# A change to a kernel

A Trainium2 kernel in Tile. Each change is traced through the code before it is run; then its result is given, and at the end why.

## The inputs

From the reference program:

~~~python
D_MODEL = 2048
BATCH = 1
SEQ = 256
DEPTH = 2
N_A_LAYERS = DEPTH // 2
N_B_LAYERS = DEPTH - N_A_LAYERS
MEM_LEN = 256
MEM_HEADS = 4
MEM_HEAD_DIM = 128
MEM_WIDTH = MEM_HEADS * MEM_HEAD_DIM
MIX_WIDTH = D_MODEL
POOL_WIDTH = MIX_WIDTH - MEM_WIDTH
POOL_WINDOWS = (2, 4, 8, 16)
N_POOL_GROUPS = len(POOL_WINDOWS)
POOL_GROUP = POOL_WIDTH // N_POOL_GROUPS
DIFF_HEAD_DIM = 64
DIFF_V_DIM = 2 * DIFF_HEAD_DIM
DIFF_HEADS = POOL_WIDTH // DIFF_V_DIM
DIFF_QK_WIDTH = DIFF_HEADS * DIFF_HEAD_DIM
DIFF_V_WIDTH = DIFF_HEADS * DIFF_V_DIM
KV_WIDTH = 2 * DIFF_QK_WIDTH + DIFF_V_WIDTH
ROPE_THETA = 500000.0
ROPE_DIM = DIFF_HEAD_DIM // 4
D_FF = 4 * D_MODEL
Q_BLOCK = 128
EPS = 1e-6
NEG_INF = -1e30
kernel_name = 'yoco_pool_diffattn_memory_hybrid'
_drawn_inputs = setup_inputs
def setup_inputs(seed: int = 0) -> dict:
    key = jax.random.key(seed)
    ks = jax.random.split(key, 20)
    f32 = jnp.float32
    def nrm(k, shape, scale):
        return jax.random.normal(k, shape, f32) * scale
    def gain(k, shape, noise=0.02):
        return 1.0 + noise * jax.random.normal(k, shape, f32)
    return {
        'x': nrm(ks[0], (BATCH, SEQ, D_MODEL), 1.0),
        'mem': nrm(ks[1], (BATCH, MEM_LEN, D_MODEL), 1.0),
        'mix_norm': gain(ks[2], (DEPTH, D_MODEL)),
        'w_in': nrm(ks[3], (DEPTH, D_MODEL, MIX_WIDTH), D_MODEL ** -0.5),
        'w_out': nrm(ks[4], (DEPTH, MIX_WIDTH, D_MODEL), 0.5 * MIX_WIDTH ** -0.5),
        'mem_norm': gain(ks[5], (DEPTH, D_MODEL)),
        'w_mem_kv': nrm(ks[6], (DEPTH, D_MODEL, 2 * MEM_WIDTH), D_MODEL ** -0.5),
        'mem_q_norm': gain(ks[7], (DEPTH, MEM_HEAD_DIM)),
        'mem_k_norm': gain(ks[8], (DEPTH, MEM_HEAD_DIM)),
        'ffn_norm': gain(ks[9], (DEPTH, D_MODEL)),
        'w_ff1': nrm(ks[10], (DEPTH, D_MODEL, D_FF), D_MODEL ** -0.5),
        'w_ff2': nrm(ks[11], (DEPTH, D_FF, D_MODEL), 0.5 * D_FF ** -0.5),
        'pool_w': nrm(ks[12], (N_A_LAYERS, N_POOL_GROUPS, POOL_GROUP, POOL_GROUP), POOL_GROUP ** -0.5),
        'pool_scale': gain(ks[13], (N_A_LAYERS, POOL_WIDTH), 0.1),
        'kv_norm': gain(ks[14], (D_MODEL,)),
        'w_kv': nrm(ks[15], (D_MODEL, KV_WIDTH), D_MODEL ** -0.5),
        'k_norm': gain(ks[16], (DIFF_HEAD_DIM,)),
        'q_norm': gain(ks[17], (N_B_LAYERS, DIFF_HEAD_DIM)),
        'diff_lambda': nrm(ks[18], (N_B_LAYERS, 4, DIFF_HEAD_DIM), 0.1),
        'subln_norm': gain(ks[19], (N_B_LAYERS, DIFF_V_DIM)),
    }
def setup_inputs(seed=0):
    import zlib
    import numpy as np
    out = dict(_drawn_inputs(seed))
    spreads = {}
    factors = {'mix_norm': 6.318,
     'mem_norm': 8.0,
     'mem_q_norm': 8.0,
     'mem_k_norm': 8.0,
     'ffn_norm': 3.539,
     'kv_norm': 8.0,
     'k_norm': 8.0,
     'q_norm': 8.0,
     'subln_norm': 8.0}
    for name, (base, spread) in spreads.items():
        noise = np.random.default_rng([zlib.crc32(name.encode()), seed]).standard_normal(out[name].shape)
        drawn = base * np.exp(spread * noise) if base else spread * noise
        out[name] = __import__('jax').numpy.asarray(drawn.astype(out[name].dtype))
    for name, factor in factors.items():
        out[name] = (out[name] * factor).astype(out[name].dtype)
    return out
~~~

## The kernel

This version passes the check below. Parts that the changes do not touch are left out, as marked.

~~~python
import math
from contextlib import ExitStack
import numpy as np
import concourse.bass as bass
import concourse.tile as tile
from concourse import mybir
from concourse._compat import with_exitstack
F32 = mybir.dt.float32
F32R = mybir.dt.float32r
BF16 = mybir.dt.bfloat16
AF = mybir.ActivationFunctionType
ALU = mybir.AluOpType
AX = mybir.AxisListType
PSUM = bass.MemoryType.PSUM
P = 128
T = 256
NK = 16
HEADS = 12
EPS = 1e-6
LAM_INIT = 0.8 - 0.6 * math.exp(-0.3)
NH = 725
NBLK = 5796
# ... lines 23 to 32 stand in the diff
    AHEAD = 4
    def __init__(self, nc, wst, wpool):
        self.nc, self.wst, self.wpool = nc, wst, wpool
        self.order = []
        self.pos = 0
        self.loaded = 0
        self.raw = {}
        self.split = {}
        self.done = 0
    def load(self, upto):
        while self.loaded < min(upto, NH):
            h = self.loaded
            n = min(1024, (NBLK - 8 * h) * P)
            t = self.wpool.tile([P, 1024], F32, tag="raw", bufs=3, name=f"raw{h}")
# ... lines 47 to 50 left out
            self.raw[h] = t
            self.loaded += 1
    def fill(self, q):
        nq = NBLK // 4
        while self.done < min(q + 1 + self.AHEAD, nq):
            i = self.done
            self.load(i // 2 + 3)
            src = self.raw[i // 2][:, (i % 2) * 512 : (i % 2) * 512 + 512]
            hi = self.wpool.tile([P, 512], F32R, tag="hi", bufs=5, name=f"hi{i}")
            lo = self.wpool.tile([P, 512], F32R, tag="lo", bufs=5, name=f"lo{i}")
            self.nc.scalar.copy(hi, src)
            self.nc.vector.tensor_sub(lo, src, hi.bitcast(F32))
            self.split[i] = (hi, lo)
            if i % 2:
                del self.raw[i // 2]
            self.done += 1
    def block(self, what):
        q, j = divmod(self.pos, 4)
        self.fill(q)
        self.order.append(what)
        self.pos += 1
        hi, lo = self.split[q]
        s = slice(j * P, j * P + P)
        if j == 3:
            del self.split[q]
        return hi[:, s], lo[:, s]
    def wide(self, what):
# ... lines 78 to 80 left out
        self.order.append(what)
# ... lines 82 to 84 left out
def trunk(ctx: ExitStack, tc: tile.TileContext, xT, memT, par, lam, cst, wst, yT):
    nc = tc.nc
    cp = ctx.enter_context(tc.tile_pool(name="cp", bufs=1))
    sp = ctx.enter_context(tc.tile_pool(name="sp", bufs=1))
    wp = ctx.enter_context(tc.tile_pool(name="wp", bufs=1))
    tp = ctx.enter_context(tc.tile_pool(name="tp", bufs=1))
# ... lines 91 to 96 stand in the diff
        pend.setdefault(now[0] + d, []).append(fn)
    def tick():
        now[0] += 1
        for fn in pend.pop(now[0], []):
            fn()
# ... lines 102 to 108 stand in the diff
    def stt(out, a, s, b, op0, op1, **kw):
        nc.vector.scalar_tensor_tensor(out=out, in0=a, scalar=s, in1=b, op0=op0, op1=op1, **kw)
    param = cp.tile([P, NPAR], F32, name="param")
    const = cp.tile([P, NCST], F32, name="const")
    lamt = cp.tile([P, NLAM], F32, name="lamt")
    memraw = sp.tile([P, NK, T], F32, tag="S1", name="memraw")
    resid = cp.tile([P, NK, T], F32, name="resid")
    nc.sync.dma_start(param, par)
# ... lines 117 to 121 left out
    feed.load(1)
    load_mem(1, 2)
    feed.load(2)
    load_mem(3, 2)
    feed.load(3)
    nc.sync.dma_start(const, cst)
# ... lines 128 to 144 stand in the diff
        l = vt("rs_l")
        nc.scalar.activation(l, mean, AF.Ln, bias=eps)
        h = vt("rs_h")
        nc.scalar.activation(h, l, AF.Exp, bias=lnc, scale=-0.5)
        t = vt("rs_t")
        nc.scalar.activation(t, h, AF.Square)
        t2 = vt("rs_t2")
        stt(t2, mean, EPS, t, ALU.add, ALU.mult)
# ... lines 153 to 159 stand in the diff
        nc.vector.tensor_mul(w[3], w[2], v)
        stt(out, w[3], 3.0 * CN * CN, w[1], ALU.subtract, ALU.mult, reverse0=True)
    def stat(name):
        return pp.tile([P, T], F32, tag="st", bufs=1, name=name)
    def split_gain(dst, src, g):
        nc.scalar.activation(dst[:, 0:T], src, AF.Copy, scale=g)
        stt(dst[:, T : 2 * T], src, g, dst[:, 0:T].bitcast(F32), ALU.mult, ALU.subtract)
    def split_plain(dst, src):
        nc.scalar.copy(dst[:, 0:T], src)
        nc.vector.tensor_sub(dst[:, T : 2 * T], src, dst[:, 0:T].bitcast(F32))
    def a_part(ps, w, l, n, ks, xs, first=True, last=True):
        for i, k in enumerate(ks):
            hi, lo = feed.block((w, l, k, n, 1))
            nc.tensor.matmul(ps, hi, xs[:, k, :], start=first and i == 0, stop=False)
            nc.tensor.matmul(
                ps[:, T : 2 * T], lo, xs[:, k, 0:T], start=False, stop=last and i == len(ks) - 1
            )
            if feed.pos % 4 == 0:
                tick()
    def c_tile(ps, w, l, n, ks, xs):
        for i, k in enumerate(ks):
            hi, lo = feed.block((w, l, k, n, 1))
            nc.tensor.matmul(ps[:, 0:T], hi, xs[:, k, 0:T], start=i == 0, stop=False)
            nc.tensor.matmul(ps[:, 0:T], hi, xs[:, k, T : 2 * T], start=False, stop=False)
            nc.tensor.matmul(ps[:, 0:T], lo, xs[:, k, 0:T], start=False, stop=i == len(ks) - 1)
            if feed.pos % 4 == 0:
                tick()
    def wide_step(ps, what, xs, k):
        hi, lo = feed.wide(what)
        for t in range(2):
            xh = xs[:, k, t * P : t * P + P]
            xl = xs[:, k, T + t * P : T + t * P + P]
            nc.tensor.matmul(ps[t], xl, hi, start=k == 0, stop=False)
            nc.tensor.matmul(ps[t], xh, hi, start=False, stop=False)
            nc.tensor.matmul(ps[t], xh, lo, start=False, stop=k == NK - 1)
        tick()
    def b_tile(ps, w, l, c, xs):
        for k in range(NK):
            wide_step(ps, (w, l, k, c, 4), xs, k)
    def rstd_from(name):
        st = stat("st_" + name)
        nc.tensor.matmul(st, ones_d, acc[name], start=True, stop=True)
# ... lines 202 to 227 stand in the diff
        nc.scalar.activation(q, src, AF.Copy, scale=gq)
        nc.scalar.activation(sq, src, AF.Square)
        y = tp.tile([P, 2], F32, tag="m2", bufs=12, name="mq_y")
        def stats():
# ... lines 232 to 238 stand in the diff
            nc.vector.tensor_mul(v2, st[:, 0:4].rearrange("p (a b) -> p a b", b=2)[:, :, 0], cols[1])
            nc.vector.tensor_scalar_add(v2, v2, EPS)
            rsqrt_cols(y, v2)
            nc.vector.tensor_mul(y, y, cols[0])
        def scores():
            s = pp.tile([P, 2, T], F32, tag="s", bufs=2, name="ms")
            for t in range(2):
                nc.tensor.matmul(s[:, t, :], q[:, t * P : t * P + P], k, start=True, stop=True)
            m = tp.tile([P, 2], F32, tag="m2", bufs=12, name="mm_max")
            nc.vector.tensor_reduce(out=m, in_=s, axis=AX.X, op=ALU.max, negate=True)
            nc.vector.tensor_mul(m, m, y)
            z = tp.tile([P, 2], F32, tag="m2", bufs=12, name="mm_sum")
            for t in range(2):
                nc.scalar.activation(
                    e[:, t, :], s[:, t, :], AF.Exp, bias=m[:, t : t + 1], scale=y[:, t : t + 1],
                    accum_out=z[:, t : t + 1],
                )
            zr = tp.tile([P, 2], F32, tag="m2", bufs=12, name="mm_rec")
# ... lines 257 to 259 left out
        def turn():
            t4 = pp.tile([P, 2, T], F32, tag="t", bufs=1, name="mt")
            for mb in range(2):
                for t in range(2):
                    nc.tensor.transpose(
                        t4[:, mb, t * P : t * P + P], e[:, t, mb * P : mb * P + P], ident
                    )
            nc.scalar.copy(pT, t4)
        def pv():
            o = pp.tile([P, T], F32, tag="o", bufs=1, name="mo")
            for mb in range(2):
                nc.tensor.matmul(o, v(mb), pT[:, mb, :], start=mb == 0, stop=mb == 1)
            nc.scalar.copy(out[:, 0:T], o)
            nc.vector.tensor_sub(out[:, T : 2 * T], o, out[:, 0:T].bitcast(F32))
        at(2, stats)
        at(3, scores)
        at(7, turn)
        at(9, pv)
    def mem_gain(l):
# ... lines 279 to 291 stand in the diff
            nc.gpsimd.tensor_mul(sq, src, src)
        nc.gpsimd.tensor_add(acc[key], acc[key], sq)
    def resid_add(ps, n):
        nc.vector.tensor_add(resid[:, n, :], resid[:, n, :], ps[:, 0:T])
        nc.vector.tensor_add(resid[:, n, :], resid[:, n, :], ps[:, T : 2 * T])
    def resid_done(n, splits):
        for dst, g in splits:
            split_gain(dst[:, n, :], resid[:, n, :], gcol(g + n))
        add_square("x", resid[:, n, :], n == 0)
    def ffn(l, xs, sz, last):
        zs = {}
        r = [None]
        def up(q):
            z = sp.tile([P, NK, 512], F32R, tag=sz[q % 2], name=f"z{l}_{q}")
            zs[q] = z
            for i in range(NK):
                ps = mmt("ff1")
                a_part(ps, "w_ff1", l, q * NK + i, range(NK), xs)
                if r[0] is None:
                    r[0] = rstd_from("x")
                c = vt("ff_c")
                nc.scalar.copy(c, ps[:, T : 2 * T])
                y = vt("ff_y")
                nc.vector.tensor_add(y, ps[:, 0:T], c)
                stt(y, y, 0.0, r[0], ALU.max, ALU.mult)
                z2 = vt("ff_z2")
                nc.scalar.activation(z2, y, AF.Square)
                nc.scalar.copy(z[:, i, 0:T], z2)
                nc.vector.tensor_sub(z[:, i, T : 2 * T], z2, z[:, i, 0:T].bitcast(F32))
        def down(q, done):
            z = zs.pop(q)
            for n in range(NK):
                ps = mmt("ff2")
                end = l == 1 and q == 3 and n == NK - 1
                for i in range(NK):
                    hi, lo = feed.block(("w_ff2", l, q * NK + i, n, 1))
                    a, b = i == 0, i == NK - 1
# ... lines 329 to 332 left out
                    else:
                        nc.tensor.matmul(ps, hi, z[:, i, :], start=a, stop=False)
                        nc.tensor.matmul(ps[:, T : 2 * T], lo, z[:, i, 0:T], start=False, stop=b)
                    if feed.pos % 4 == 0:
                        tick()
# ... lines 338 to 357 left out
    mk = big[:, 3264:4288].rearrange("p (h t) -> p h t", h=4)
# ... lines 359 to 364 left out
    mv = cp.tile([P, 2, 512], F32, name="mv")
    mems = sp.tile([P, NK, 512], F32R, tag="S0", name="mems0")
    xs = sp.tile([P, NK, 512], F32R, tag="S2", name="xs0")
    def mem_chunk(k):
        split_gain(mems[:, k, :], memraw[:, k, :], gcol(G_MEM + k))
        add_square("mem", memraw[:, k, :], k == 0)
    def x_chunk(k):
# ... lines 372 to 379 stand in the diff
        if k % 2 == 0 and k + 5 < NK:
            load_mem(k + 5, min(2, NK - k - 5))
        if k % 2 == 0:
# ... lines 383 to 410 stand in the diff
        mem_head(
            ps[:, 0:T], mqg0, x_c, mk[:, h, :], lambda mb, h=h: mv[:, mb, h * P : h * P + P],
            ebuf[h % 2], pTb, cat[:, 12 + h, :],
        )
    pooled = sp.tile([P, 12, 512], F32R, tag="S1", name="pooled")
    def group_u(g):
        up = ups[g % 2]
        for c in range(3):
            ps = mmt("u")
            c_tile(ps, "w_in", 0, 3 * g + c, range(NK), xs)
            nc.vector.tensor_mul(up[:, c, 16:], ps[:, 0:T], x_r[0])
# ... lines 422 to 424 left out
        for i in range(g + 1):
            d = 1 << i
            lo = 2 * d - 1
            nxt = sbs[i % 2]
            steps.append((nxt[:, :, lo:], cur[:, :, lo:], cur[:, :, lo - d : 272 - d]))
            cur = nxt
        for i, (o, a, b) in enumerate(steps):
            at(i + 1, lambda o=o, a=a, b=b: nc.vector.tensor_add(o, a, b))
        res = sbs[(g + 1) % 2][:, :, 16:]
        def mean():
            stt(res, cur[:, :, 16:], 1.0 / w, up[:, :, 16:], ALU.mult, ALU.subtract)
            inv = const[:, C_INV : C_INV + w].unsqueeze(1).to_broadcast([P, 3, w])
            nc.vector.tensor_mul(res[:, :, 0:w], cur[:, :, 16 : 16 + w], inv)
            nc.vector.tensor_sub(res[:, :, 0:w], res[:, :, 0:w], up[:, :, 16 : 16 + w])
        at(g + 2, mean)
        for c in range(3):
            at(g + 3 + c, lambda c=c: split_plain(pooled[:, 3 * g + c, :], res[:, c, :]))
    def group_w(g):
        for n in range(3):
            ps = pp.tile([P, 512], F32, tag="s", bufs=2, name="pw")
            for i in range(3):
                hi, lo = feed.block(("pool_w", g, i, n, 1))
                x_i = pooled[:, 3 * g + i, :]
                nc.tensor.matmul(ps[:, 0:T], hi, x_i[:, 0:T], start=i == 0, stop=False)
                nc.tensor.matmul(ps[:, 0:T], hi, x_i[:, T : 2 * T], start=False, stop=False)
                nc.tensor.matmul(ps[:, 0:T], lo, x_i[:, 0:T], start=False, stop=i == 2)
                if feed.pos % 4 == 0:
                    tick()
            split_gain(cat[:, 3 * g + n, :], ps[:, 0:T], gcol(G_PS + 3 * g + n))
    def out_tiles(l, cat, ks, lead, fx, between):
        first = [mmt("wo") for _ in range(3)]
        for n in range(3):
            a_part(first[n], "w_out", l, n, ks[:lead], cat, last=False)
        between()
        for n in range(NK):
            if n < 3:
                ps = first[n]
                a_part(ps, "w_out", l, n, ks[lead:], cat, first=False)
            else:
                ps = mmt("wo")
                a_part(ps, "w_out", l, n, ks, cat)
            resid_add(ps, n)
            resid_done(n, [(fx, G_FFN + 16 * l)])
    group_u(3)
    group_u(2)
    group_w(3)
    group_u(1)
    group_w(2)
    group_u(0)
    group_w(1)
    def last_group():
        group_w(0)
        flush()
    fx = sp.tile([P, NK, 512], F32R, tag="S2", name="fx0")
    order0 = [9, 10, 11, 6, 7, 8, 3, 4, 5, 12, 13, 14, 15, 0, 1, 2]
    out_tiles(0, cat, order0, 13, fx, last_group)
    down = ffn(0, fx, ("S1", "S0"), False)
    x_kv = sp.tile([P, NK, 512], F32R, tag="S2", name="x_kv")
    x_mx = sp.tile([P, NK, 512], F32R, tag="S1", name="x_mx")
    down(lambda n: resid_done(n, [(x_kv, G_KV), (x_mx, G_MIX + 16)]))
# ... lines 485 to 520 stand in the diff
        nc.sync.dma_start(t, memT[:, 4 * p : 4 * p + 4, :])
        for k in range(4):
            at(
                6 + 2 * k,
                lambda k=k: split_gain(mems1[:, 4 * p + k, :], t[:, k, :], gcol(G_MEM + 16 + 4 * p + k)),
# ... lines 526 to 542 stand in the diff
                vv[:, t, 512 * c : 512 * c + 512], ps[t], AF.Copy, scale=c1[0][:, t : t + 1]
            )
# ... lines 545 to 566 stand in the diff
        lt = vt("lt")
        nc.vector.tensor_mul(lt[:, 0:64], lp[:, 2 * i, :], lp[:, 2 * i + 1, :])
        nc.vector.tensor_reduce(out=ld[:, i : i + 1], in_=lt[:, 0:64], axis=AX.X, op=ALU.add)
    le = tp.tile([P, 2], F32, tag="m2", bufs=12, name="le")
    nc.scalar.activation(le, ld, AF.Exp)
    nlam = cp.tile([P, 1], F32, name="nlam")
    nc.vector.tensor_sub(nlam, le[:, 1:2], le[:, 0:1])
# ... lines 574 to 623 stand in the diff
            for m, q in enumerate((q1, q2)):
                kk = kT[hh : hh + 64, 6 * m + j, :]
                nc.tensor.matmul(s1[:, m, :], q[hh : hh + 64, P:T], kk, start=True, stop=False)
                nc.tensor.matmul(s1[:, m, P:T], idb, mkb, start=False, stop=True)
            for m, q in enumerate((q1, q2)):
                kk = kT[hh : hh + 64, 6 * m + j, 0:P]
                nc.tensor.matmul(s0[:, m, :], q[hh : hh + 64, 0:P], kk, start=True, stop=False)
                nc.tensor.matmul(s0[:, m, :], idb, mkb, start=False, stop=True)
            mx = tp.tile([P, 4], F32, tag="m4", bufs=6, name="mx")
            z = tp.tile([P, 4], F32, tag="m4", bufs=6, name="z")
            for i, t, s, e in ((0, 1, s1, e1), (2, 0, s0, e0)):
                mi = mx[:, i : i + 2]
                nc.vector.tensor_reduce(out=mi, in_=s, axis=AX.X, op=ALU.max, negate=True)
                nc.vector.tensor_mul(mi, mi, yh[:, t, :])
                for m in range(2):
                    nc.scalar.activation(
                        e[:, m, :], s[:, m, :], AF.Exp, bias=mx[:, i + m : i + m + 1],
                        scale=yh[:, t, m : m + 1], accum_out=z[:, i + m : i + m + 1],
                    )
            zr = tp.tile([P, 4], F32, tag="m4", bufs=6, name="zr")
            nc.vector.reciprocal(zr, z)
            zl = tp.tile([P, 2], F32, tag="m2", bufs=12, name="zl")
            nc.vector.tensor_scalar_mul(zl, zr.rearrange("p (i m) -> p i m", m=2)[:, :, 1], nlam)
            for i, e, dst in ((0, e1, a[:, P : P + T]), (1, e0, a[:, 0:P])):
                nc.vector.tensor_scalar_mul(e[:, 1, :], e[:, 1, :], zl[:, i : i + 1])
                stt(dst, e[:, 0, :], zr[:, 2 * i : 2 * i + 1], e[:, 1, :], ALU.mult, ALU.add)
        def turn():
            t3 = pp.tile([P, 384], F32, tag="t", bufs=1, name="dt")
            for i in range(3):
                nc.tensor.transpose(t3[:, i * P : i * P + P], a[:, i * P : i * P + P], ident)
            nc.scalar.copy(aT, t3)
        def pv():
            o = pp.tile([P, 2, P], F32, tag="o", bufs=1, name="do")
            hs = slice(h * P, h * P + P)
# ... lines 658 to 660 left out
            osb = tp.tile([P, 2, P], F32, tag="osb", bufs=2, name="osb")
            nc.vector.tensor_copy(osb, o)
            ss = tp.tile([P, 2], F32, tag="m2", bufs=12, name="o_ss")
            junk = vt("o_sq")
            for t in range(2):
                nc.scalar.activation(
                    junk[:, t * P : t * P + P], osb[:, t, :], AF.Square, accum_out=ss[:, t : t + 1]
                )
            v = tp.tile([P, 2], F32, tag="m2", bufs=12, name="o_v")
            nc.vector.tensor_scalar(
                out=v, in0=ss, scalar1=1.0 / P, scalar2=EPS, op0=ALU.mult, op1=ALU.add
            )
            yo = tp.tile([P, 2], F32, tag="m2", bufs=12, name="o_y")
            rsqrt_cols(yo, v)
            for t in range(2):
                nc.vector.tensor_scalar_mul(osb[:, t, :], osb[:, t, :], yo[:, t : t + 1])
            def back():
                f = pp.tile([P, T], F32, tag="st", bufs=1, name="o_t")
                for t in range(2):
                    nc.tensor.transpose(f[:, t * P : t * P + P], osb[:, t, :], ident)
                split_gain(cat1[:, h, :], f, gsub)
            at(4, back)
# ... lines 683 to 703 stand in the diff
        mem_head(
            ps[:, 0:T], mqg1, c1, mk1[:, h, :], lambda mb, h=h: mv1[:, mb, h * P : h * P + P],
            em1[h % 2], pT1, cat1[:, 12 + h, :],
        )
    fx1 = sp.tile([P, NK, 512], F32R, tag="S1", name="fx1")
    out_tiles(1, cat1, list(range(NK)), 12, fx1, flush)
    down = ffn(1, fx1, ("S2", "S0"), True)
    def store(n):
        queue = nc.sync if n >= 13 else nc.gpsimd
        queue.dma_start(yT[:, n, :], resid[:, n, :])
    down(store)
    assert feed.pos == NBLK, feed.pos
    return feed.order
def _constants():
    c = np.zeros((P, NCST), np.float32)
    c[:, C_ID : C_ID + P] = np.eye(P)
    c[:, C_MASK : C_MASK + P] = np.where(np.arange(P)[None, :] > np.arange(P)[:, None], -1e30, 0.0)
# ... lines 721 to 733 stand in the diff
    p = np.zeros((P, NPAR), np.float32)
    for l in range(2):
        p[:, G_MIX + 16 * l : G_MIX + 16 * l + 16] = a["mix_norm"][l].reshape(16, P).T
        p[:, G_MEM + 16 * l : G_MEM + 16 * l + 16] = a["mem_norm"][l].reshape(16, P).T
        p[:, G_FFN + 16 * l : G_FFN + 16 * l + 16] = a["ffn_norm"][l].reshape(16, P).T
        p[:, G_MQ + l] = a["mem_q_norm"][l]
# ... lines 740 to 751 stand in the diff
    import concourse.bacc as _bacc
    from concourse.bass_utils import run_bass_kernel_spmd as _run
    a = {k: np.asarray(v) for k, v in inputs.items()}
    def chunks(v):
        return np.ascontiguousarray(v.reshape(T, NK, P).transpose(2, 1, 0))
    arrays = {
        "in_x": chunks(a["x"][0]),
        "in_mem": chunks(a["mem"][0]),
        "in_par": _params(a),
        "in_lam": np.ascontiguousarray(np.broadcast_to(a["diff_lambda"][0].reshape(1, NLAM), (P, NLAM))),
# ... lines 762 to 764 left out
    args = [
        nc.dram_tensor(n, v.shape, mybir.dt.from_np(v.dtype), kind="ExternalInput").ap()
        for n, v in arrays.items()
    ]
    args.append(nc.dram_tensor("in_w", (NH, P, 1024), F32, kind="ExternalInput").ap())
    args.append(nc.dram_tensor("out_y", (P, NK, T), F32, kind="ExternalOutput").ap())
    with tile.TileContext(nc) as tc:
        order = trunk(tc, *args)
    w = np.zeros((NH, P, 1024), np.float32)
# ... lines 774 to 784 stand in the diff
    y = r.results[0]["out_y"]
    return np.ascontiguousarray(y.transpose(2, 1, 0)).reshape(1, T, NK * P)
~~~

## The check

Each version is built for the chip and then run in the instruction-level simulator with its race detector on. The run must end, and the outputs must be finite and agree with the reference within bounds. A version can fail by a data race, a semaphore race, a deadlock, NaN or inf, wrong values, a read of memory that it has not written, or a refusal by the build. The simulator fills memory that was never written with NaN and refuses most reads of bytes that still belong to an earlier tile. Tile gives a tile its slot at its first write; tiles of one tag take their slots in the order in which the code first writes them, while other ready work may be reordered; a deadlock over slots is found when the kernel is built. The race detector takes semaphore waits and drains, with what follows from them, as order. Queue order serves between TensorE's matmuls and transposes, except in the row-tile case below; on another engine it does not order a compute instruction's write after an earlier compute instruction's read, whatever the distance. It also counts as data races, when nothing orders them, two engines on one PSUM bank and 32-partition quadrant, reads included; two matmuls from different row tiles of one tiling mode into one bank and quadrant; and two Pool instructions in which different Q7 cores both read or both write the same 16 partitions, the cores being counted from each operand's start partition. A wait on an engine's compute instruction covers its earlier compute instructions. Most reads of SBUF or PSUM bytes last written under another tensor's name are refused, padding included.

## Change 1, to the kernel above

~~~diff
--- before.py
+++ after.py
@@ -23,10 +23,11 @@
 CN = 0.5 ** (1.0 / 3.0)
 LNC = math.log(CN)
 G_MIX, G_MEM, G_FFN, G_KV = 0, 32, 64, 96
-G_PS, G_MQ, G_MK, G_QN, G_KN, G_SUB = 112, 124, 126, 128, 130, 132
-NPAR = 133
-C_ID, C_MASK, C_COS, C_SIN, C_INV = 0, 128, 256, 512, 768
-NCST = 784
+G_PS, G_MQ, G_MK, G_QN, G_KN, G_SUB = 112, 124, 126, 128, 129, 130
+G_QR, G_KR = 131, 163
+NPAR = 195
+C_ID, C_MASK, C_COS, C_SIN, C_INV = 0, 128, 256, 288, 320
+NCST = 336
 NLAM = 256
 WIN = (2, 4, 8, 16)
 class Feed:
@@ -91,6 +92,7 @@
     pp = ctx.enter_context(tc.tile_pool(name="pp", bufs=1, space=PSUM))
     nc.scalar.preload_act_table_set("natural_log_exp_and_others")
     feed = Feed(nc, wst, wp)
+    acc = {}
     pend = {}
     now = [0]
     def at(d, fn):
@@ -102,7 +104,7 @@
     def flush():
         while pend:
             tick()
-    def vt(name, bufs=9):
+    def vt(name, bufs=8):
         return tp.tile([P, T], F32, tag="v", bufs=bufs, name=name)
     def mmt(name):
         return pp.tile([P, 512], F32, tag="mm", bufs=3, name=name)
@@ -128,17 +130,13 @@
     nc.sync.dma_start(lamt, lam)
     ident = const[:, C_ID : C_ID + P]
     ones_d = cp.tile([P, P], F32, name="ones_d")
-    ones_h = cp.tile([P, P], F32, name="ones_h")
-    ones_b = cp.tile([P, P], F32, name="ones_b")
+    ones_h = cp.tile([P, 2], F32, name="ones_h")
     eps = cp.tile([P, 1], F32, name="eps")
     lnc = cp.tile([P, 1], F32, name="lnc")
     nc.vector.memset(ones_d, 1.0 / 2048)
     nc.vector.memset(eps, EPS)
     nc.vector.memset(lnc, LNC)
     nc.gpsimd.memset(ones_h, 1.0 / 128)
-    nc.gpsimd.memset(ones_b, 0.0)
-    nc.gpsimd.memset(ones_b[0:64, 0:64], 1.0 / 64)
-    nc.gpsimd.memset(ones_b[64:128, 64:128], 1.0 / 64)
     def gcol(c):
         return param[:, c : c + 1]
     def rsqrt(out, mean):
@@ -153,7 +151,7 @@
         stt(out, t2, 3.0 * CN * CN, h, ALU.subtract, ALU.mult, reverse0=True)
     def rsqrt_cols(out, v):
         n = v.shape[-1]
-        w = [tp.tile([P, 8], F32, tag="w8", bufs=8, name="rc")[:, :n] for _ in range(4)]
+        w = [tp.tile([P, 16], F32, tag="w8", bufs=8, name="rc")[:, :n] for _ in range(4)]
         nc.scalar.activation(w[0], v, AF.Ln)
         nc.scalar.activation(w[1], w[0], AF.Exp, bias=lnc, scale=-0.5)
         nc.vector.tensor_mul(w[2], w[1], w[1])
@@ -202,26 +200,97 @@
         r = cp.tile([P, T], F32, tag="r_" + name, name="r_" + name)
         rsqrt(r, st)
         return r
-    def columns(name, bc):
-        t = pp.tile([P, 512], F32, tag="t", bufs=1, name="tc_" + name)
+    def columns(name):
+        st = stat("tc_" + name)
         for i in range(2):
-            nc.tensor.transpose(t[:, i * P : i * P + P], bc[:, i * P : i * P + P], ident)
+            nc.tensor.matmul(
+                st[:, 2 * i : 2 * i + 2], acc[name][:, i * P : i * P + P], ones_d[:, 0:2],
+                start=True, stop=True,
+            )
+        v = tp.tile([P, 2], F32, tag="m2", bufs=12, name="cv")
+        nc.vector.tensor_scalar_add(v, st[:, 0:4].rearrange("p (a b) -> p a b", b=2)[:, :, 0], EPS)
         col = cp.tile([P, 2], F32, tag="c_" + name, name="c_" + name)
-        nc.vector.tensor_copy(col, t.rearrange("p (a b) -> p a b", b=P)[:, 0:2, 0])
+        rsqrt_cols(col, v)
         col2 = cp.tile([P, 2], F32, tag="d_" + name, name="d_" + name)
         nc.vector.tensor_mul(col2, col, col)
         return col, col2
-    def mem_norm(src, r, gain, dst, lag=2):
-        nc.vector.tensor_mul(dst, src, r)
-        sq = vt("mn_sq")
-        nc.scalar.activation(sq, dst, AF.Square)
-        def stats():
-            st = stat("st_mn")
-            nc.tensor.matmul(st, ones_h, sq, start=True, stop=True)
-            y = vt("mn_y")
-            rsqrt(y, st)
-            stt(dst, dst, gain, y, ALU.mult, ALU.mult)
-        at(lag, stats)
+    def key_rows(ps, cols, d):
+        n = 512 // d
+        raw = tp.tile([P, 2, 512], F32, tag="rows", bufs=2, name="krow")
+        v = tp.tile([P, 2, n], F32, tag="w16", bufs=6, name="kv")
+        for t in range(2):
+            nc.scalar.activation(raw[:, t, :], ps[t], AF.Copy, scale=cols[0][:, t : t + 1])
+            sq = tp.tile([P, 512], F32, tag="rowsq", bufs=1, name="ksq")
+            nc.scalar.activation(sq, raw[:, t, :], AF.Square)
+            nc.vector.tensor_reduce(
+                out=v[:, t, :], in_=sq.rearrange("p (h d) -> p h d", d=d), axis=AX.X, op=ALU.add
+            )
+        v = v.rearrange("p t n -> p (t n)")
+        nc.vector.tensor_scalar(out=v, in0=v, scalar1=1.0 / d, scalar2=EPS, op0=ALU.mult, op1=ALU.add)
+        y = tp.tile([P, 2 * n], F32, tag="w16", bufs=6, name="ky")
+        rsqrt_cols(y, v)
+        for t in range(2):
+            rows = raw[:, t, :].rearrange("p (h d) -> p h d", d=d)
+            yb = y[:, t * n : t * n + n].unsqueeze(2).to_broadcast([P, n, d])
+            nc.vector.tensor_mul(rows, rows, yb)
+        return raw
+    def query_rows(ps, cols):
+        raw = tp.tile([P, 2, 512], F32, tag="rows", bufs=2, name="qrow")
+        v = tp.tile([P, 16], F32, tag="w16", bufs=6, name="qv")
+        for t in range(2):
+            nc.scalar.copy(raw[:, t, :], ps[t])
+            sq = tp.tile([P, 512], F32, tag="rowsq", bufs=1, name="qsq")
+            nc.scalar.activation(sq, raw[:, t, :], AF.Square, scale=0.125)
+            nc.vector.tensor_reduce(
+                out=v[:, 8 * t : 8 * t + 8], in_=sq.rearrange("p (h d) -> p h d", d=64),
+                axis=AX.X, op=ALU.add,
+            )
+            nc.vector.tensor_scalar(
+                out=v[:, 8 * t : 8 * t + 8], in0=v[:, 8 * t : 8 * t + 8],
+                scalar1=cols[1][:, t : t + 1], scalar2=EPS, op0=ALU.mult, op1=ALU.add,
+            )
+        return raw, v
+    def query_scale(v, cols):
+        y = tp.tile([P, 16], F32, tag="y16", bufs=3, name="qy")
+        rsqrt_cols(y, v)
+        for t in range(2):
+            nc.vector.tensor_scalar_mul(
+                y[:, 8 * t : 8 * t + 8], y[:, 8 * t : 8 * t + 8], cols[0][:, t : t + 1]
+            )
+        return y
+    def rope(raw, tabs):
+        for t in range(2):
+            rows = raw[:, t, :].rearrange("p (h d) -> p h d", d=64)
+            c, s = (x[:, 16 * t : 16 * t + 16].unsqueeze(1) for x in tabs)
+            a = tp.tile([P, 8, 16], F32, tag="rope_a", bufs=2, name="ra")
+            b = tp.tile([P, 8, 16], F32, tag="rope_b", bufs=2, name="rb")
+            nc.vector.tensor_mul(a, rows[:, :, 0:16], c.to_broadcast([P, 8, 16]))
+            nc.vector.tensor_mul(
+                b[:, :, 0:8], rows[:, :, 8:16], s[:, :, 0:8].to_broadcast([P, 8, 8])
+            )
+            nc.vector.tensor_mul(
+                b[:, :, 8:16], rows[:, :, 0:8], s[:, :, 8:16].to_broadcast([P, 8, 8])
+            )
+            nc.vector.tensor_add(rows[:, :, 0:16], a, b)
+    def rope_tables(g, name):
+        tabs = []
+        for i, c in enumerate((C_COS, C_SIN)):
+            t = cp.tile([P, 32], F32, name=f"{name}{i}")
+            gb = param[:, g + 16 * i : g + 16 * i + 16].unsqueeze(1).to_broadcast([P, 2, 16])
+            nc.vector.tensor_mul(
+                t.rearrange("p (a b) -> p a b", a=2),
+                const[:, c : c + 32].rearrange("p (a b) -> p a b", a=2), gb,
+            )
+            tabs.append(t)
+        return tabs
+    def turn_rows(raw, i, dst, g):
+        t4 = pp.tile([P, 2, T], F32, tag="t", bufs=1, name="tr")
+        for c in range(2):
+            for t in range(2):
+                nc.tensor.transpose(
+                    t4[:, c, t * P : t * P + P], raw[:, t, (i + c) * P : (i + c) * P + P], ident
+                )
+        nc.scalar.activation(dst, t4, AF.Copy, scale=g)
     def mem_head(src, gq, cols, k, v, e, pT, out):
         q = tp.tile([P, T], F32, tag="q", bufs=2, name="mq")
         sq = vt("mq_sq")
@@ -232,7 +301,7 @@
             st = stat("st_mq")
             for t in range(2):
                 nc.tensor.matmul(
-                    st[:, 2 * t : 2 * t + 2], sq[:, t * P : t * P + P], ones_h[:, 0:2],
+                    st[:, 2 * t : 2 * t + 2], sq[:, t * P : t * P + P], ones_h,
                     start=True, stop=True,
                 )
             v2 = tp.tile([P, 2], F32, tag="m2", bufs=12, name="mq_v")
@@ -279,13 +348,12 @@
         g = cp.tile([P, 1], F32, tag=f"mqg{l}", name=f"mqg{l}")
         nc.vector.tensor_scalar_mul(g, gcol(G_MQ + l), 128.0 ** -0.5)
         return g
-    acc = {}
     def add_square(key, src, first, act=False):
         if first:
             acc[key] = tp.tile([P, T], F32, tag="acc", bufs=2, name="acc")
             nc.gpsimd.tensor_mul(acc[key], src, src)
             return
-        sq = tp.tile([P, T], F32, tag="psq", bufs=3, name="psq")
+        sq = tp.tile([P, T], F32, tag="psq", bufs=2, name="psq")
         if act:
             nc.scalar.activation(sq, src, AF.Square)
         else:
@@ -372,8 +440,10 @@
         split_gain(xs[:, k, :], resid[:, k, :], gcol(G_MIX + k))
         add_square("x", resid[:, k, :], k == 0, act=True)
     mem_chunk(0)
-    kps = [mmt("mk0") for _ in range(3)] + [pp.tile([P, 512], F32, tag="o", bufs=1, name="mk0")]
+    kps = [mmt("mk0") for _ in range(2)]
     vps = [pp.tile([P, 512], F32, tag="s", bufs=2, name="mv0") for _ in range(2)]
+    mem_c = []
+    at(30, lambda: mem_c.extend(columns("mem")))
     for k in range(NK):
         if k + 1 < NK:
             mem_chunk(k + 1)
@@ -383,28 +453,20 @@
             load_x(k, 2)
         if k >= 4:
             x_chunk(k - 4)
-        if k == 14:
-            mem_r = rstd_from("mem")
-        for n in range(4):
-            hi, lo = feed.block(("w_mem_kv", 0, k, n, 1))
-            ps = kps[n][:, 0:T]
-            nc.tensor.matmul(ps, hi, mems[:, k, 0:T], start=k == 0, stop=False)
-            nc.tensor.matmul(ps, hi, mems[:, k, T : 2 * T], start=False, stop=False)
-            nc.tensor.matmul(ps, lo, mems[:, k, 0:T], start=False, stop=k == NK - 1)
-        tick()
+        wide_step(kps, ("w_mem_kv", 0, k, 0, 4), mems, k)
         wide_step(vps, ("w_mem_kv", 0, k, 1, 4), mems, k)
     for k in range(12, NK):
         x_chunk(k)
-    mem_c = columns("mem", mem_r)
-    for n in range(4):
-        mem_norm(kps[n][:, 0:T], mem_r, gcol(G_MK + 0), mk[:, n, :], 2 + n)
+    mrow = key_rows(kps, mem_c, P)
+    for i in range(2):
+        at(4 + i, lambda i=i: turn_rows(mrow, 2 * i, mk[:, 2 * i : 2 * i + 2, :], gcol(G_MK)))
     for t in range(2):
         nc.scalar.activation(mv[:, t, :], vps[t], AF.Copy, scale=mem_c[0][:, t : t + 1])
     cat = sp.tile([P, NK, 512], F32R, tag="S0", name="cat0")
     mqg0 = mem_gain(0)
     x_r, x_c = [], []
     at(3, lambda: x_r.append(rstd_from("x")))
-    at(5, lambda: x_c.extend(columns("x", x_r[0])))
+    at(4, lambda: x_c.extend(columns("x")))
     for h in range(4):
         ps = mmt("mq0")
         c_tile(ps, "w_in", 0, 12 + h, range(NK), xs)
@@ -485,36 +547,6 @@
     kv = sp.tile([P, 6144], F32, tag="big", name="big1")
     kT = kv[:, 0:3072].rearrange("p (c t) -> p c t", c=12)
     vv = kv[:, 3072:6144].rearrange("p (a d) -> p a d", a=2)
-    def rope_tables(g, scale):
-        tabs = []
-        for i, c in enumerate((C_COS, C_SIN)):
-            t = cp.tile([P, T], F32, tag=f"rope{i}", name=f"rope{i}")
-            nc.vector.tensor_scalar(
-                out=t, in0=const[:, c : c + T], scalar1=gcol(g + i), scalar2=scale,
-                op0=ALU.mult, op1=ALU.mult,
-            )
-            tabs.append(t)
-        return tabs
-    swap = [i + 8 for i in range(8)] + list(range(8)) + list(range(16, 32))
-    def k_norm(src, r, tabs, dst, lag=2):
-        raw = tp.tile([P, T], F32, tag="raw2", bufs=3, name="qk_raw")
-        nc.vector.tensor_mul(raw, src, r)
-        sq = vt("qk_sq")
-        nc.scalar.activation(sq, raw, AF.Square)
-        sh = vt("qk_sh")
-        nc.vector.stream_shuffle(sh, raw, swap)
-        t1 = vt("qk_t1")
-        nc.gpsimd.tensor_mul(t1, raw, tabs[0])
-        nc.vector.tensor_mul(sh, sh, tabs[1])
-        t3 = vt("qk_t3")
-        nc.vector.tensor_add(t3, t1, sh)
-        def stats():
-            st = stat("st_qk")
-            nc.tensor.matmul(st, ones_b, sq, start=True, stop=True)
-            y = vt("qk_y")
-            rsqrt(y, st)
-            nc.vector.tensor_mul(dst, t3, y)
-        at(lag, stats)
     mems1 = sp.tile([P, NK, 512], F32R, tag="S0", name="mems1")
     def mem_again(p):
         t = wp.tile([P, 4, T], F32, tag="raw", bufs=3, name="memraw1")
@@ -526,17 +558,30 @@
             )
     for p in range(4):
         at(46 + 9 * p, lambda p=p: mem_again(p))
-    r1 = None
-    ktab = rope_tables(G_KN, 1.0)
-    for n in range(12):
-        ps = mmt("k1")
-        c_tile(ps, "w_kv", 0, n, range(NK), x_kv)
-        if r1 is None:
-            r1 = rstd_from("x")
-            c1 = columns("x", r1)
-        k_norm(ps[:, 0:T], r1, ktab, kT[:, n, :])
+    ktab = rope_tables(G_KR, "krope")
+    qtab = rope_tables(G_QR, "qrope")
+    qcol = cp.tile([P, 1], F32, name="qcol")
+    nc.vector.tensor_scalar_mul(qcol, gcol(G_QN), 0.125)
+    def pair_of_banks(c, name):
+        if c % 2:
+            return [pp.tile([P, 512], F32, tag="s", bufs=2, name=name) for _ in range(2)]
+        return [mmt(name) for _ in range(2)]
+    c1 = []
+    at(6, lambda: c1.extend(columns("x")))
     for c in range(3):
-        ps = [pp.tile([P, 512], F32, tag="s", bufs=2, name="v1") if c % 2 else mmt("v1") for _ in range(2)]
+        ps = pair_of_banks(c, "k1")
+        b_tile(ps, "w_kv", 0, c, x_kv)
+        rows = key_rows(ps, c1, 64)
+        rope(rows, ktab)
+        for i in range(2):
+            at(
+                6 + i,
+                lambda i=i, c=c, rows=rows: turn_rows(
+                    rows, 2 * i, kT[:, 4 * c + 2 * i : 4 * c + 2 * i + 2, :], gcol(G_KN)
+                ),
+            )
+    for c in range(3):
+        ps = pair_of_banks(c + 1, "v1")
         b_tile(ps, "w_kv", 0, 3 + c, x_kv)
         for t in range(2):
             nc.scalar.activation(
@@ -545,22 +590,27 @@
     att = sp.tile([P, 8192], F32, tag="S2", name="att")
     mk1 = att[:, 0:1024].rearrange("p (h t) -> p h t", h=4)
     mqg1 = mem_gain(1)
-    for n in range(4):
-        ps = mmt("mk1")
-        c_tile(ps, "w_mem_kv", 1, n, range(NK), mems1)
-        mem_norm(ps[:, 0:T], mem_r, gcol(G_MK + 1), mk1[:, n, :])
-    ps = [pp.tile([P, 512], F32, tag="s", bufs=2, name="mv1") for _ in range(2)]
+    ps = pair_of_banks(0, "mk1")
+    b_tile(ps, "w_mem_kv", 1, 0, mems1)
+    mrow1 = key_rows(ps, mem_c, P)
+    for i in range(2):
+        at(5 + i, lambda i=i: turn_rows(mrow1, 2 * i, mk1[:, 2 * i : 2 * i + 2, :], gcol(G_MK + 1)))
+    ps = pair_of_banks(1, "mv1")
     b_tile(ps, "w_mem_kv", 1, 1, mems1)
-    mv1 = att[:, 1024:2048].rearrange("p (a d) -> p a d", a=2)
+    mv1 = mv
     for t in range(2):
         nc.scalar.activation(mv1[:, t, :], ps[t], AF.Copy, scale=mem_c[0][:, t : t + 1])
-    e1b = [att[:, 2048 + i * 512 : 2560 + i * 512].rearrange("p (m t) -> p m t", m=2) for i in range(2)]
-    e0b = [att[:, 3072 + i * 256 : 3328 + i * 256].rearrange("p (m t) -> p m t", m=2) for i in range(2)]
-    ab = [att[:, 3584 + i * 384 : 3968 + i * 384] for i in range(2)]
-    aTb = [att[:, 4352 + i * 384 : 4736 + i * 384] for i in range(2)]
-    pT1 = att[:, 5120:5632].rearrange("p (a t) -> p a t", a=2)
-    qb = [att[:, 5632 + i * 256 : 5888 + i * 256] for i in range(6)]
-    em1 = [att[:, 7168 + i * 512 : 7680 + i * 512].rearrange("p (a t) -> p a t", a=2) for i in range(2)]
+    off = [1024]
+    def carve(n):
+        off[0] += n
+        return att[:, off[0] - n : off[0]]
+    e1b = [carve(512).rearrange("p (m t) -> p m t", m=2) for _ in range(2)]
+    e0b = [carve(256).rearrange("p (m t) -> p m t", m=2) for _ in range(2)]
+    ab = [carve(384) for _ in range(2)]
+    aTb = [carve(384) for _ in range(2)]
+    pT1 = carve(512).rearrange("p (a t) -> p a t", a=2)
+    qb = [carve(512).rearrange("p (m t) -> p m t", m=2) for _ in range(4)]
+    em1 = [carve(512).rearrange("p (a t) -> p a t", a=2) for _ in range(2)]
     lp = lamt.rearrange("p (a d) -> p a d", a=4)
     ld = tp.tile([P, 2], F32, tag="m2", bufs=12, name="ld")
     for i in range(2):
@@ -574,50 +624,16 @@
     nc.vector.tensor_scalar_add(nlam, nlam, -LAM_INIT)
     gsub = cp.tile([P, 1], F32, name="gsub")
     nc.vector.tensor_scalar_mul(gsub, gcol(G_SUB), 1.0 - LAM_INIT)
-    ones_p = cp.tile([P, 2], F32, name="ones_p")
-    nc.vector.tensor_copy(ones_p, ones_b[:, 0:P:64])
     idb = cp.tile([P, P], BF16, name="idb")
     nc.vector.tensor_copy(idb, ident)
     mkb = cp.tile([P, P], BF16, name="mkb")
     nc.vector.tensor_copy(mkb, const[:, C_MASK : C_MASK + P])
     cat1 = sp.tile([P, NK, 512], F32R, tag="S0", name="cat1")
-    def q_rope(src, dst, sq):
-        raw = tp.tile([P, T], F32, tag="raw2", bufs=3, name="q_raw")
-        nc.scalar.copy(raw, src)
-        nc.scalar.activation(sq, raw, AF.Square)
-        sh = vt("q_sh")
-        nc.vector.stream_shuffle(sh, raw, swap)
-        t1 = vt("q_t1")
-        nc.gpsimd.tensor_mul(t1, raw, qtab[0])
-        nc.vector.tensor_mul(sh, sh, qtab[1])
-        nc.vector.tensor_add(dst, t1, sh)
-    def pair_stats(sqs, y):
-        def go():
-            st = stat("st_q")
-            for t in range(2):
-                for m in range(2):
-                    c = 4 * t + 2 * m
-                    nc.tensor.matmul(
-                        st[:, c : c + 2], sqs[m][:, t * P : t * P + P], ones_p,
-                        start=True, stop=True,
-                    )
-            v = tp.tile([P, 8], F32, tag="w8", bufs=8, name="pv")
-            for t in range(2):
-                nc.vector.tensor_scalar(
-                    out=v[:, 4 * t : 4 * t + 4], in0=st[:, 4 * t : 4 * t + 4],
-                    scalar1=c1[1][:, t : t + 1], scalar2=EPS, op0=ALU.mult, op1=ALU.add,
-                )
-            rsqrt_cols(y, v)
-            for t in range(2):
-                nc.vector.tensor_scalar_mul(
-                    y[:, 4 * t : 4 * t + 4], y[:, 4 * t : 4 * t + 4], c1[0][:, t : t + 1]
-                )
-        return go
     def diff_head(h, q1, q2, y, lag):
         hh = (h % 2) * 64
         j = h // 2
         e1, e0, a, aT = e1b[h % 2], e0b[h % 2], ab[h % 2], aTb[h % 2]
-        yh = y.rearrange("p (t m h) -> p t m h", t=2, m=2)[:, :, :, h % 2]
+        yh = y.rearrange("p (t j m h) -> p t j m h", t=2, j=2, m=2)[:, :, j % 2, :, h % 2]
         def scores():
             s1 = pp.tile([P, 2, T], F32, tag="s", bufs=2, name="s1")
             s0 = pp.tile([P, 2, P], F32, tag="s", bufs=2, name="s0")
@@ -683,21 +699,18 @@
         at(lag, scores)
         at(lag + 4, turn)
         at(lag + 6, pv)
-    qtab = rope_tables(G_QN, 0.125)
-    for j in range(6):
-        qs, sqs = [], []
-        for m in range(2):
-            ps = mmt("q1")
-            c_tile(ps, "w_in", 1, 6 * m + j, range(NK), x_mx)
-            q = qb[(2 * j + m) % 6]
-            sq = tp.tile([P, T], F32, tag="qsq", bufs=3, name="qsq")
-            q_rope(ps[:, 0:T], q, sq)
-            qs.append(q)
-            sqs.append(sq)
-        y = tp.tile([P, 8], F32, tag="y8", bufs=3, name="y8")
-        at(1, pair_stats(sqs, y))
-        diff_head(2 * j, qs[0], qs[1], y, 3)
-        diff_head(2 * j + 1, qs[0], qs[1], y, 6)
+    for c in range(3):
+        ps = pair_of_banks(0, "q1")
+        b_tile(ps, "w_in_q", 1, c, x_mx)
+        rows, v = query_rows(ps, c1)
+        rope(rows, qtab)
+        y = query_scale(v, c1)
+        for i in range(2):
+            j = 2 * c + i
+            q = qb[j % 4]
+            at(3 + i, lambda i=i, q=q, rows=rows: turn_rows(rows, 2 * i, q, qcol))
+            for g in range(2):
+                diff_head(2 * j + g, q[:, 0, :], q[:, 1, :], y, 5 + 3 * (2 * i + g))
     for h in range(4):
         ps = mmt("mq1")
         c_tile(ps, "w_in", 1, 12 + h, range(NK), x_mx)
@@ -721,13 +734,11 @@
     pos = np.arange(T, dtype=np.float32)
     inv = np.float32(500000.0) ** (-(np.arange(8, dtype=np.float32) * np.float32(2.0)) / np.float32(16.0))
     ang = (pos[:, None] * inv[None, :].astype(np.float32)).astype(np.float32)
-    cos, sin = np.cos(ang).T, np.sin(ang).T
-    c[:, C_COS : C_COS + T] = 1.0
-    for b in (0, 64):
-        c[b : b + 8, C_COS : C_COS + T] = cos
-        c[b + 8 : b + 16, C_COS : C_COS + T] = cos
-        c[b : b + 8, C_SIN : C_SIN + T] = -sin
-        c[b + 8 : b + 16, C_SIN : C_SIN + T] = sin
+    cos, sin = np.cos(ang), np.sin(ang)
+    for t in range(2):
+        r = slice(t * P, t * P + P)
+        c[:, C_COS + 16 * t : C_COS + 16 * t + 16] = np.concatenate([cos[r], cos[r]], 1)
+        c[:, C_SIN + 16 * t : C_SIN + 16 * t + 16] = np.concatenate([-sin[r], sin[r]], 1)
     c[:, C_INV : C_INV + 16] = (1.0 / np.arange(1, 17)).astype(np.float32)
     return c
 def _params(a):
@@ -740,12 +751,11 @@
         p[:, G_MK + l] = a["mem_k_norm"][l]
     p[:, G_KV : G_KV + 16] = a["kv_norm"].reshape(16, P).T
     p[:, G_PS : G_PS + 12] = a["pool_scale"][0].reshape(12, P).T
-    turn = np.arange(64)
-    turn[0:8], turn[8:16] = np.arange(8, 16), np.arange(0, 8)
-    for c, g in ((G_QN, a["q_norm"][0]), (G_KN, a["k_norm"])):
+    for c, rows, g in ((G_QN, G_QR, a["q_norm"][0]), (G_KN, G_KR, a["k_norm"])):
         for b in (0, 64):
-            p[b : b + 64, c] = g
-            p[b : b + 64, c + 1] = g[turn]
+            p[b : b + 16, c] = 1.0
+            p[b + 16 : b + 64, c] = g[16:]
+        p[:, rows : rows + 32] = np.concatenate([g[0:16], g[8:16], g[0:8]])[None]
     p[:, G_SUB] = a["subln_norm"][0]
     return p
 def kernel(**inputs):
@@ -774,11 +784,14 @@
     mats = {n: a[n] for n in ("w_in", "w_out", "w_mem_kv", "w_ff1", "w_ff2")}
     mats["pool_w"] = a["pool_w"][0]
     mats["w_kv"] = a["w_kv"][None]
+    q = a["w_in"][:, :, :1536].reshape(2, 2048, 2, 3, 2, P)
+    mats["w_in_q"] = q.transpose(0, 1, 3, 4, 2, 5).reshape(2, 2048, 1536)
     pos = 0
     for name, l, k, n, width in order:
         h, b = divmod(pos, 8)
         s = width * P
-        w[h, :, b * P : b * P + s] = mats[name][l, k * P : k * P + P, n * s : n * s + s]
+        m = mats[name][l, k * P : k * P + P]
+        w[h, :, b * P : b * P + s] = m[:, n * s : n * s + s]
         pos += width
     arrays["in_w"] = w
     r = _run(nc, [arrays], core_ids=[0])
~~~

### Trace

1. Hunks in order.
   - Columns: G_QN/G_KN/G_SUB become 128/129/130, G_QR 131, G_KR 163, NPAR 195, NCST 336.
   - `acc` moves up; tag "v" drops to 8 buffers; `ones_b` goes; `ones_h` is [P, 2]; "w8" tiles widen to 16.
   - `columns` now uses matmuls into tag "st".
   - New: `key_rows`, `query_rows`, `query_scale`, `rope`, `rope_tables`, `turn_rows`, with tags "rows" (2), "rowsq" (1), "w16" (6), "y16" (3), "rope_a"/"rope_b" (2 each), and PSUM tag "t".
   - "psq" drops to 2 buffers.
   - Layer-0 memory keys use two "mm" banks and `wide_step`; `mem_c` comes at tick 30; `x_c` comes at 4.
   - Layer 1: k, memory k and q become `b_tile` products; `mv1 = mv`; `att` is carved again; `yh` is indexed anew; the `diff_head` lags change.
   - Host: cos/sin tables, gains, and `w_in_q` packing.

2. Parameter columns. G_QR covers 131..162 and G_KR 163..194, so 195 columns suffice. C_INV 320 plus 16 is 336. Rows `g[0:16], g[8:16], g[0:8]` give 32 values. In `rope`, `b[:, :, 0:8]` takes rows 8:16 times -sin·g[8:16], and `b[:, :, 8:16]` takes rows 0:8 times sin·g[0:8]. That is the old rotation with its gain folded in; the column gain is then 1 for 0..15 and g beyond.

3. Is `acc["mem"]` whole when `columns("mem")` runs? Each k gives two ticks, so tick 30 closes k = 14. `mem_chunk(15)` is issued at the head of k = 14, before it. `key_rows(kps, mem_c, P)` follows tick 32, so the list is filled. The two [128, 2] matmuls use `start=True` on separate columns of one bank, and neither accumulates afterwards, so the cleared bits do no harm.

4. PSUM tags: mm 3, s 2, t 1, o 1, st 1 make eight banks. `kps` takes two mm and `vps` both s. In layer 1 the k pairs alternate mm, s, mm, the v pairs s, mm, s, then mk1 takes mm and mv1 takes s. All operands read from PSUM go to ScalarE or VectorE, and the new GpSimd work is none. No bank count is exceeded.

5. Slots of "rows": `mrow` is turned 4 and 5 ticks on; each k pair is turned 6 and 7 ticks after its `key_rows`. The next `key_rows` comes 16 ticks later, so its predecessors' readers are already issued. Two buffers hold. "y16" has three tiles for three c.

6. Layer-0 use of `mk`: turns at ticks 4 and 5; `mem_head` for h = 0 is called after four ticks and its `scores` runs at 7. The keys are written first. `x_c` is extended at tick 4, and `stats` reads it at 6.

7. Space. Removed per partition: const 1792, ones about 1016, "v" 1024, "psq" 1024, "raw2" 3072, "qsq" 3072, old rope tables 2048, r_mem 1024, about 14072 bytes. Added: param 248, rows 8192, rowsq 2048, rope_a/b 2048, tables 512, w16 384, w8 256, y16 96, qcol about 32, about 13816. The net is a slight fall. `carve` runs 1024 + 1024 + 512 + 768 + 768 + 512 + 2048 + 1024 = 7680, inside 8192.
   The tables in `rope_tables` carry only `name=`; four different names are given, and the printed lines do not show how an absent tag is resolved when a name is passed. No finding rests on it.

8. Query indices. `reshape(2, 2048, 2, 3, 2, P)` then `transpose(0, 1, 3, 4, 2, 5)` orders the columns as c, i, m, 128. Old block 6m + j with j = 2c + i lands at block 2i + m of group c. `turn_rows(rows, 2 * i, q, qcol)` puts m on q's middle axis. The y column is 8t + 4i + 2m + h%2, matching `"p (t j m h) -> p t j m h"` with j % 2 = i. `scale=0.125` squared is 1/64, the mean. Block count: 3·16·4 = 192, equal to 12·16. The arithmetic agrees.

9. Do the deferred head steps still finish before `cat1` is read? Let N be the tick count after the c = 2 `b_tile`. The lags are `5 + 3 * (2 * i + g)`: heads 8, 9, 10, 11 get 5, 8, 11, 14. `at(lag + 6, pv)` and, inside pv, `at(4, back)` write `split_gain(cat1[:, h, :], f, gsub)` at lag + 10. So `cat1[:, 8]` is written at N+15, 9 at N+18, 10 at N+21, and 11 at N+24.

10. The reader. After the q loop, four `c_tile` calls of 16 blocks give 4 ticks each: N+1 to N+16. Nothing flushes there. Then `out_tiles(1, cat1, list(range(NK)), 12, fx1, flush)` first runs `a_part(first[n], "w_out", l, n, ks[:lead], cat, last=False)` for n = 0 over k = 0..11. Its ticks come after k = 3 (N+17), k = 7 (N+18) and k = 11 (N+19). Blocks 8..11 are thus issued between N+18 and N+19. Heads 8 and 9 are in place, head 9 with no tick to spare. `xs[:, 10, :]` and `xs[:, 11, :]` are read before ticks N+21 and N+24 write them. `between()`, the flush, comes only after all three leading parts.

11. Does that disagree with the passing timing? The old lags for j = 5 were 3 and 6, so the last `back` fell at N+16, the last tick of the mq1 tiles, just before `out_tiles`. The old count closes exactly; the new one is 8 ticks late.

12. Could Tile save it? Dependencies follow the order in which the code issues accesses. The matmul is issued before the write, so Tile records a write after a read and makes `back` wait for the matmul. No edge makes the matmul wait for `back`. No other line writes `cat1[:, 10, :]` earlier: `mem_head` writes only 12..15. `cat1` sits in slot S0, last held by `mems1`, so those bytes still belong to another tile.

13. Remaining place: `mv1 = mv` overwrites layer-0 values after all layer-0 `pv` readers were issued and flushed by `last_group`, so Tile orders it.

14. Forecast: the one certain fault is step 10, met on every schedule: the layer-1 output projection reads chunks 10 and 11 of `cat1` before anything has written them under that tile. It should show as a refused read of an earlier tile's bytes, ahead of any NaN or wrong value in the output.

Verdict before the run: it reads memory that it has not written, or goes out of bounds (chance of passing: 4 in 100).

### Result

The version read memory that it had not written, or went out of bounds.

~~~text
RuntimeError: Attempt to read data for sbuf tensor cat1_12543 (id: 2473) accessed memory that's potentially conflicting with
  - mems1_10846 (line 550, id: 2078)
~~~

## Trying a fix

Steps 9 to 12 already found this fault. The refused tensor, `cat1_12543`, is read in S0 where `mems1_10846` last wrote: the leading `w_out` matmuls take chunks 10 and 11 before their `back` steps. The leading set must hold only finished chunks; 12 and 13 qualify, at N+13 and N+17.

~~~diff
--- before.py
+++ after.py
@@ -720,5 +720,6 @@
         )
     fx1 = sp.tile([P, NK, 512], F32R, tag="S1", name="fx1")
-    out_tiles(1, cat1, list(range(NK)), 12, fx1, flush)
+    order1 = list(range(10)) + [12, 13, 10, 11, 14, 15]
+    out_tiles(1, cat1, order1, 12, fx1, flush)
     down = ffn(1, fx1, ("S2", "S0"), True)
     def store(n):
~~~

Chunk 9 is written at N+18 and read after that tick; 12 and 13 are written by N+17 and read before N+19. Chunks 10, 11, 14 and 15 follow the flush. Twelve leading blocks keep the tick grouping, and `feed.block` records the new order for weight packing. No space or bank is added. The remaining risk is a later error, such as wrong query packing or a race, that the refusal hid. Chance of passing: 87 in 100.

The patched version passed the check.

The run confirms that putting 12 and 13 in the lead and 10 and 11 behind `flush` removes the refusal and leaves outputs within bounds; it was not run on a chip. The patch cures the order of issue. It gives up only the natural summation order in `w_out`: the lead keeps twelve blocks and the lags stand. Chunk 9 has no tick to spare. Shorter lags for c = 2 may be another place to mend.

## Why change 1 failed

The rule that decides the case comes from Tile: it orders accesses as the code issues them, so a read issued before its write gets no wait for it. Before the change, the short lags 3 and 6 of the last pair had `back` issued by the end of the mq1 tiles, ahead of the same `out_tiles` call.

A chip would be harmed (not run): the code leaves the matmul to multiply stale `mems1` bytes into the output.

The trace in hindsight. The forecast was right. Steps 9, 10 and 12 decided it and hold.

Step 11 is false in "The old count closes exactly; the new one is 8 ticks late". The last tick before chunks 8 to 11 are read is N+18, two past the mq1 tiles. The old writes thus had two ticks spare; the new ones are late by 3 (chunk 10) and 6 (chunk 11).

Step 7's space sums, 14072 and 13816, recount correctly. Its doubt about tables carrying only `name=` is settled for this build, since the patched version passed. The finding rested on printed lines only.

To carry over. When deferred work is rescheduled by tick lags, add up the whole chain of nested `at` calls to the final write, and compare it with the tick at which the code issues the first read of that chunk.
